# A change to a kernel

A Trainium2 kernel in Tile for eight cores. Each change is traced through the code before it is run; then its result is given, and at the end why.

## The inputs

From the reference program:

~~~python
D_MODEL = 1024
BATCH = 1
SEQ = 1024
DEPTH = 1
CONV_DIM = D_MODEL
CONV_KERNEL = 31
POOL_DIM = D_MODEL
POOL_WINDOWS = (2, 4, 8, 16)
N_POOL_GROUPS = len(POOL_WINDOWS)
POOL_GROUP_DIM = POOL_DIM // N_POOL_GROUPS
POOL_OUT_GROUP_DIM = D_MODEL // N_POOL_GROUPS
D_FF = 2816
FFN_KERNEL = 3
IN_COLS = 2 * CONV_DIM + POOL_DIM + 2 * D_MODEL
EPS = 1e-6
kernel_name = "hybrid_gated_conformer_pool_block"
_drawn_inputs = setup_float32
def setup_float32(seed: int = 0) -> dict:
    key = jax.random.key(0)
    ks = jax.random.split(key, 20)
    f32 = jnp.float32
    nrm = lambda k, shape: jax.random.normal(k, shape, f32)
    L, D = DEPTH, D_MODEL
    return {
        "x": nrm(ks[0], (BATCH, SEQ, D)),
        "w_in": nrm(ks[1], (L, D, IN_COLS)) * D ** -0.5,
        "b_in": nrm(ks[2], (L, IN_COLS)) * 0.02,
        "conv_dw_w": nrm(ks[3], (L, CONV_KERNEL, CONV_DIM)) * CONV_KERNEL ** -0.5,
        "conv_dw_b": nrm(ks[4], (L, CONV_DIM)) * 0.02,
        "conv_ln_g": 1.0 + 0.05 * nrm(ks[5], (L, CONV_DIM)),
        "conv_ln_b": 0.02 * nrm(ks[6], (L, CONV_DIM)),
        "conv_w_out": nrm(ks[7], (L, CONV_DIM, D)) * CONV_DIM ** -0.5,
        "pool_w": nrm(ks[8], (L, N_POOL_GROUPS, POOL_GROUP_DIM, POOL_OUT_GROUP_DIM)) * POOL_GROUP_DIM ** -0.5,
        "pool_scale": 1.0 + 0.05 * nrm(ks[9], (L, D)),
        "mix_w_out": nrm(ks[10], (L, D, D)) * D ** -0.5,
        "norm_mix": 1.0 + 0.05 * nrm(ks[11], (L, D)),
        "ffn_w_up": nrm(ks[12], (L, D, 2 * D_FF)) * D ** -0.5,
        "ffn_dw_w": nrm(ks[13], (L, FFN_KERNEL, 2 * D_FF)) * FFN_KERNEL ** -0.5,
        "ffn_dw_b": nrm(ks[14], (L, 2 * D_FF)) * 0.02,
        "ffn_w_down": nrm(ks[15], (L, D_FF, D)) * D_FF ** -0.5,
        "norm_ffn": 1.0 + 0.05 * nrm(ks[16], (L, D)),
        "norm_final": 1.0 + 0.05 * nrm(ks[17], (D,)),
    }
def setup_float32(seed=0):
    import zlib
    import numpy as np
    out = dict(_drawn_inputs(seed))
    spreads = {}
    factors = {'b_in': 6.445,
     'conv_dw_b': 4.413,
     'conv_ln_g': 2.858,
     'conv_ln_b': 8.0,
     'ffn_dw_b': 4.066,
     'pool_scale': 3.492,
     'norm_ffn': 2.711}
    for name, (base, spread) in spreads.items():
        noise = np.random.default_rng([zlib.crc32(name.encode()), seed]).standard_normal(out[name].shape)
        drawn = base * np.exp(spread * noise) if base else spread * noise
        out[name] = __import__('jax').numpy.asarray(drawn.astype(out[name].dtype))
    for name, factor in factors.items():
        out[name] = (out[name] * factor).astype(out[name].dtype)
    return out
def setup_inputs():
    return {k: jnp.asarray(v).astype(jnp.bfloat16) for k, v in setup_float32(0).items()}
~~~

## The kernel

This version passes the check below.

~~~python
import concourse.bass as bass
from concourse import mybir
from concourse.libnrt import CoreAddress, get_dma_mask_from_physical, logical_to_physical_core_id
BF = mybir.dt.bfloat16
F32 = mybir.dt.float32
ACT = mybir.ActivationFunctionType
ALU = mybir.AluOpType
ENG = mybir.EngineType
GROUPS = [list(range(8))]
EPS = 1e-6
T = 1024
D = 1024
KW = 31
NS = 36
FS = 352
KG = [(0,), (1,), (2, 3), (4, 5), (6, 7)]
KI = {k: (g, ks.index(k)) for g, ks in enumerate(KG) for k in ks}
FB = [(0, 128), (128, 128), (256, 96)]
MESH = ("core_a", "core_b", "hbm")
def input_shard_spec():
    return {
        "x": (None, MESH, None),
        "conv_dw_w": (None, None, MESH),
        "conv_dw_b": (None, MESH),
        "ffn_w_down": (None, MESH, None),
    }
def kernel(tc, ins, outs):
    with (
        tc.sbuf_pool(name="sb", bufs=1) as sb,
        tc.sbuf_pool(name="wk", bufs=2) as wk,
        tc.psum_pool(name="ps", bufs=8) as psp,
        tc.manual_schedule(),
    ):
        _body(tc, tc.nc, ins, outs[0], ins["x"][0], sb, wk, psp)
def _body(tc, nc, ins, out, x, sb, wk, psp):
    def bank(shape, name, dt=F32):
        return psp.tile(shape, dt, tag="ps", name=name)
    epsx = sb.tile([128, 2], F32, name="epsx")
    nc.vector.memset(epsx[:, 0:1], D * EPS)
    nc.vector.memset(epsx[:, 1:2], EPS)
    dum = sb.tile([128, 8], F32, name="dum")
    def preload(func, col, src=None):
        src = epsx[:, 0:1] if src is None else src
        p = src.shape[0]
        nc.scalar.activation(dum[0:p, col:col + 1], src, func, scale=0.0, bias=epsx[0:p, 0:1])
    xo = sb.tile([128, D], BF, name="xo")
    nc.sync.dma_start(out=xo[:], in_=x[:, :])
    va0 = sb.tile([8, 128], BF, name="va0")
    nc.scalar.dma_start(out=va0[:], in_=ins["norm_mix"][0].rearrange("(k p) -> k p", p=128))
    cw = sb.tile([KW, 128], BF, name="cw")
    nc.scalar.dma_start(out=cw[:], in_=ins["conv_dw_w"][0])
    preload(ACT.Sqrt, 0)
    wz = sb.tile([128, 512], BF, name="wz")
    nc.vector.memset(wz[:], 0.0)
    def keep_warm(n, name):
        pw = bank([128, 512], name)
        for _ in range(n):
            nc.tensor.matmul(pw[:], lhsT=wz[:, 0:128], rhs=wz[:], start=True, stop=True)
    keep_warm(7, "ps_k0")
    pid_s = nc.sync.partition_id()
    w_in = ins["w_in"][0].rearrange("(k p) n -> p k n", p=128)
    w_own = [sb.tile([128, 8, 128], BF, name=f"wown{j}") for j in range(3)]
    def load_w(j):
        nc.sync.dma_start(out=w_own[j][:], in_=w_in[:, :, bass.ds(pid_s * 128 + j * 1024, 128)])
    load_w(1)
    load_w(0)
    va1 = sb.tile([6, 128], BF, name="va1")
    b3 = ins["b_in"][0, 0:3072].rearrange("(j r p) -> j r p", r=8, p=128)
    b2 = ins["b_in"][0, 3072:5120].rearrange("(r j p) -> r j p", r=8, p=128)
    nc.sync.dma_start(out=va1[0:3, :], in_=b3[:, bass.ds(pid_s, 1), :].rearrange("j o p -> (j o) p"))
    nc.sync.dma_start(out=va1[3:5, :], in_=b2[bass.ds(pid_s, 1), :, :].rearrange("o j p -> (o j) p"))
    nc.sync.dma_start(out=va1[5:6, :], in_=ins["conv_dw_b"][:])
    ident = sb.tile([128, 128], BF, name="ident")
    nc.gpsimd.memset(ident[:], 0.0)
    nc.gpsimd.affine_select(
        out=ident[:], in_=ident[:], compare_op=ALU.not_equal, fill=1.0, base=0,
        pattern=[[-1, 128]], channel_multiplier=1,
    )
    ident32 = sb.tile([128, 128], BF, name="ident32")
    nc.vector.tensor_scalar_mul(ident32[:], ident[:], 32.0)
    identf = sb.tile([128, 128], F32, name="identf")
    nc.vector.tensor_copy(identf[:], ident[:])
    onesm = sb.tile([128, 128], BF, name="onesm")
    nc.vector.memset(onesm[:], 1.0 / 1024.0)
    onesf = sb.tile([128, 128], F32, name="onesf")
    nc.vector.memset(onesf[:], 1.0)
    nhalf = sb.tile([128, 2], F32, name="nhalf")
    nc.vector.memset(nhalf[:], -0.5)
    corr = sb.tile([128, 8, 4, 16], F32, name="corr")
    io = sb.tile([128, 16], F32, name="io")
    nc.gpsimd.iota(io[:], pattern=[[1, 16]], base=1, channel_multiplier=0, allow_small_or_imprecise_dtypes=True)
    nc.vector.memset(corr[:], 1.0)
    for g in range(4):
        w = float(2 << g)
        nc.vector.tensor_scalar(corr[:, 0, g, :], io[:], w, 1.0 / w, op0=ALU.min, op1=ALU.mult)
    nc.vector.reciprocal(corr[:, 0, :, :], corr[:, 0, :, :])
    pid_v = nc.vector.partition_id()
    cor = sb.tile([128, 4, 16], F32, name="cor")
    nc.vector.tensor_copy(cor[:], corr[:, bass.ds(pid_v, 1), :, :].rearrange("p o g t -> p (o g) t"))
    hT = [sb.tile([128, 8, len(ks), 128], BF, name=f"hT{g}", tag=f"hT{g}") for g, ks in enumerate(KG)]
    u_ph = sb.tile([128, 4, 256], BF, name="u_ph")
    u4 = sb.tile([128, 4, 264], BF, name="u4")
    nc.vector.memset(u4[:, :, 0:8], 0.0)
    snd_p = sb.tile([128, 8, 144], BF, name="snd_p")
    snd_u = sb.tile([128, 8, 128], BF, name="snd_u")
    snd_g = sb.tile([128, 8, 2, 128], BF, name="snd_g", tag="go1")
    rcv_p = sb.tile([128, 8, 144], BF, name="rcv_p")
    rcv_u = sb.tile([128, 8, 128], BF, name="rcv_u")
    rcv_g = sb.tile([128, 8, 2, 128], BF, name="rcv_g", tag="pa1")
    nc.vector.memset(snd_p[:, 0, 0:16], 0.0)
    et = sb.tile([128, 4, NS, 32], BF, name="et", tag="et")
    va_t = sb.tile([128, 8], F32, name="va_t")
    va_b = sb.tile([128, 6], F32, name="va_b")
    def to_columns(dst, src, n):
        pt = bank([128, 64], "ps_t", BF)
        nc.tensor.transpose(pt[:, 0:n], src[0:n, :], ident[0:n, 0:n])
        nc.vector.tensor_copy(dst[:, 0:n], pt[:, 0:n])
    def norm_send(cc, src, ssum, rest, gcol, hs, dst, sems, nm, after=lambda: None):
        sr = sb.tile([128, 2], F32, name=f"sr{nm}")
        nc.scalar.activation(sr[:, 0:1], ssum, ACT.Sqrt, bias=rest)
        after()
        nc.vector.reciprocal(sr[:, 1:2], sr[:, 0:1])
        dt = sb.tile([128, 128], BF, name=f"diag{nm}")
        nc.vector.tensor_scalar_mul(dt[:], ident32[:], sr[:, 1:2])
        pss = []
        for ks in KG:
            ps = bank([128, 2, 128], "ps_x")
            for i, k in enumerate(ks):
                nc.tensor.matmul(
                    ps[:, i, :], lhsT=src[:, 128 * k:128 * k + 128], rhs=dt[:], start=True, stop=True
                )
            pss.append(ps)
        for g, ks in enumerate(KG):
            for i, k in enumerate(ks):
                if g % 2 == 0:
                    nc.vector.tensor_scalar_mul(hs[g][:, i, :], pss[g][:, i, :], gcol(k))
                else:
                    nc.scalar.activation(hs[g][:, i, :], pss[g][:, i, :], ACT.Copy, scale=gcol(k))
            cc.remote_dma_broadcast_einops(
                dst[g][:], hs[g][:], remote_sem=sems[g], repeat="R p k t -> S p R k t"
            )
        for g in range(len(KG)):
            cc.wait_inc(sems[g], 16, acquire=[dst[g][:]])
    def rhs_h(k, h):
        return hT[KI[k][0]][:, 4 * h:4 * h + 4, KI[k][1], :]
    def proj(lhs, h, name):
        ps = bank([128, 512], name)
        for k in range(8):
            nc.tensor.matmul(ps[:], lhsT=lhs(k), rhs=rhs_h(k, h), start=(k == 0), stop=(k == 7))
        return ps
    def uout(h, pg, pv):
        sg = wk.tile([128, 512], BF, name="sg", tag="sg")
        nc.scalar.activation(sg[:], pg[:], ACT.Sigmoid, bias=va_b[:, 1:2])
        nc.vector.scalar_tensor_tensor(
            out=u_ph[:, :, 128 * h:128 * h + 128].rearrange("p q m -> p m q"),
            in0=pv[:].rearrange("p (m q) -> p m q", q=4), scalar=va_b[:, 0:1],
            in1=sg[:].rearrange("p (m q) -> p m q", q=4), op0=ALU.add, op1=ALU.mult,
        )
    cwr = sb.tile([KW, 4, 4, 32], BF, name="cwr")
    nc.vector.tensor_copy(
        cwr[:], cw[:].rearrange("k (g c) -> k g c", g=4).unsqueeze(2).to_broadcast([KW, 4, 4, 32])
    )
    rev = sb.tile([KW, 39], BF, name="rev")
    nc.gpsimd.memset(rev[:], 0.0)
    nc.gpsimd.affine_select(
        out=rev[:], in_=rev[:], compare_op=ALU.not_equal, fill=1.0, base=-33,
        pattern=[[1, 39]], channel_multiplier=1,
    )
    mk = sb.tile([128, 32], BF, name="mk")
    nc.gpsimd.tensor_tensor(mk[:], ident[:, 0:32], ident[:, 32:64], ALU.add)
    nc.gpsimd.tensor_tensor(mk[:], mk[:], ident[:, 64:96], ALU.add)
    nc.gpsimd.tensor_tensor(mk[:], mk[:], ident[:, 96:128], ALU.add)
    def build_taps():
        ps = bank([128, 4, 39], "ps_w")
        for g in range(4):
            nc.tensor.matmul(
                ps[:, g, :], lhsT=cwr[:, g, :, :].rearrange("k q c -> k (q c)"), rhs=rev[:],
                start=True, stop=True,
            )
        wt = sb.tile([128, 4, NS], F32, name="wt")
        for q in range(4):
            sl = slice(32 * q, 32 * q + 32)
            nc.vector.tensor_copy(wt[sl, :, :], ps[sl, :, 3 - q:39 - q])
        for g in range(4):
            nc.gpsimd.tensor_tensor(
                et[:, g, :, :], mk[:].unsqueeze(1).to_broadcast([128, NS, 32]),
                wt[:, g, :].unsqueeze(2).to_broadcast([128, NS, 32]), ALU.mult,
            )
    def shuffle_in(h):
        ps = bank([128, 4, 128], "ps_si")
        for g in range(4):
            for q in range(4):
                nc.tensor.matmul(
                    ps[32 * q:32 * q + 32, g, :], lhsT=ident[:, 32 * g:32 * g + 32],
                    rhs=u_ph[:, q, 128 * h:128 * h + 128], start=True, stop=True, skip_group_check=True,
                )
        nc.vector.tensor_copy(u4[:, 0:2, 8 + 128 * h:136 + 128 * h], ps[:, 0:2, :])
        nc.scalar.copy(u4[:, 2:4, 8 + 128 * h:136 + 128 * h], ps[:, 2:4, :])
    def conv(h):
        ps = bank([128, 4, 128], "ps_c")
        for g in range(4):
            for j in range(9):
                nc.tensor.matmul(
                    ps[:, g, :], lhsT=et[:, g, 4 * j:4 * j + 4, :].rearrange("p s c -> p (s c)"),
                    rhs=u4[:, g, 8 + 128 * h - j:136 + 128 * h - j], start=(j == 0), stop=(j == 8),
                )
        y4 = wk.tile([128, 4, 128], BF, name="y4", tag="y4")
        nc.vector.tensor_copy(y4[:, 0:2, :], ps[:, 0:2, :])
        nc.scalar.copy(y4[:, 2:4, :], ps[:, 2:4, :])
        return y4
    def shuffle_out(h, y4):
        ps = bank([128, 4, 128], "ps_so")
        for p in range(4):
            for g in range(4):
                nc.tensor.matmul(
                    ps[32 * g:32 * g + 32, p, :], lhsT=ident[:, 32 * p:32 * p + 32],
                    rhs=y4[:, g, :], start=True, stop=True, skip_group_check=True,
                )
        dst = snd_u[:, 4 * h:4 * h + 4, :].rearrange("c s (m p) -> c (s m) p", p=4)
        src = ps[:].rearrange("c p m -> c m p")
        if h == 0:
            nc.vector.tensor_scalar_add(dst, src, va_b[:, 5:6])
        else:
            nc.scalar.activation(dst, src, ACT.Identity, bias=va_b[:, 5:6])
    sums = []
    def pool_sum(g):
        prev = sums[g - 1] if g else rcv_p
        sh = 1 << g
        n = 8 - 2 * g
        lo = 2 * sh - 1
        cur = sb.tile([128, n, 144], F32, name=f"sum{g}", tag=f"sum{g}")
        off = 0 if g == 0 else 2
        nc.gpsimd.tensor_tensor(
            cur[:, :, lo:144], prev[:, off:off + n, lo:144], prev[:, off:off + n, lo - sh:144 - sh], ALU.add
        )
        sums.append(cur)
    def pool_fix():
        for g in range(4):
            nc.gpsimd.tensor_tensor(
                sums[g][:, 0:2, 16:32], sums[g][:, 0:2, 16:32],
                cor[:, g, :].unsqueeze(1).to_broadcast([128, 2, 16]), ALU.mult
            )
    def pool_out(g):
        nc.vector.scalar_tensor_tensor(
            out=pooled[:, 2 * g:2 * g + 2, :], in0=sums[g][:, 0:2, 16:144], scalar=1.0 / (2 << g),
            in1=rcv_p[:, 2 * g:2 * g + 2, 16:144], op0=ALU.mult, op1=ALU.subtract,
        )
    with tc.collective(
        replica_groups=GROUPS, shared_outs=[t[:] for t in hT] + [rcv_p[:], rcv_u[:], rcv_g[:]], sems=8
    ) as cc:
        selz = sb.tile([128, 200], BF, name="selz")
        nc.vector.memset(selz[:], 0.0)
        nc.vector.tensor_tensor(selz[:, 67:131:4], mk[:, 0:16], mk[:, 16:32], ALU.add)
        four = sb.tile([32, 128], BF, name="four")
        nc.gpsimd.memset(four[:], 1.0)
        for base, step, chan in ((0, 1, -4), (3, -1, 4)):
            nc.gpsimd.affine_select(
                out=four[:], in_=four[:], compare_op=ALU.is_ge, fill=0.0, base=base,
                pattern=[[step, 128]], channel_multiplier=chan,
            )
        to_columns(va_t, va0, 8)
        ss = sb.tile([128, 1], F32, name="ss")
        junk = wk.tile([128, D], BF, name="junk", tag="junk")
        nc.scalar.activation(junk[:], xo[:], ACT.Square, accum_out=ss[:])
        hs0 = [sb.tile([128, len(ks), 128], BF, name=f"hsa{g}", tag=f"hs{g}") for g, ks in enumerate(KG)]
        norm_send(cc, xo, ss[:], epsx[:, 0:1], lambda k: va_t[:, k:k + 1], hs0, hT, cc.sems[0:5], "a")
        preload(ACT.Sigmoid, 1, hs0[3][:, 1, 0:1])
        keep_warm(3, "ps_k1")
        pgv = [[bank([128, 512], "ps_gv") for h in range(2)] for j in range(2)]
        for k in range(8):
            for j in (1, 0):
                for h in range(2):
                    nc.tensor.matmul(
                        pgv[j][h][:], lhsT=w_own[j][:, k, :], rhs=rhs_h(k, h), start=(k == 0), stop=(k == 7)
                    )
            if k == 2:
                to_columns(va_b, va1, 6)
                build_taps()
                pk = bank([128, 128], "ps_t")
                nc.tensor.matmul(pk[:], lhsT=four[:], rhs=four[:], start=True, stop=True)
                blk = sb.tile([128, 128], F32, name="blk")
                nc.vector.tensor_copy(blk[:], pk[:])
        vb = sb.tile([24, 128], BF, name="vb")
        w_gab = sb.tile([128, 8, 256], BF, name="w_gab", tag="go0")
        w_p = sb.tile([128, 4, 2, 256], BF, name="w_p", tag="pa0")
        ps_b = sb.tile([128, D], BF, name="ps_b")
        w_u = sb.tile([128, 8, 2, FS], BF, name="w_u")
        w_d = sb.tile([128, 3, D], BF, name="w_d")
        vf = sb.tile([4, 2, FS], BF, name="vf")
        gfr = sb.tile([128, 256], BF, name="gfr")
        nc.vector.tensor_copy(w_own[2][0:1, 0, 0:1], hT[4][0:1, 7, 1, 0:1])
        load_w(2)
        nc.sync.dma_start(out=w_gab[:], in_=w_in[:, :, bass.ds(pid_s * 256 + 3072, 256)])
        for i, n in enumerate(("conv_ln_g", "conv_ln_b", "norm_ffn")):
            nc.sync.dma_start(out=vb[8 * i:8 * i + 8, :], in_=ins[n][0].rearrange("(k p) -> k p", p=128))
        def load_full(t, name, parts, which):
            v = ins[name][0].rearrange("(k p) n -> p k n", p=128)
            n = 8 // parts
            for h in which:
                nc.sync.dma_start(out=t[:, n * h:n * h + n, :], in_=v[:, n * h:n * h + n, :])
        nc.sync.dma_start(out=w_p[:], in_=ins["pool_w"][0].rearrange("g (k p) n -> p g k n", p=128))
        nc.sync.dma_start(out=ps_b[:], in_=ins["pool_scale"][0:1, :].to_broadcast([128, D]))
        w_o = sb.tile([128, 8, D], BF, name="w_o", tag="w_o")
        load_full(w_o, "conv_w_out", 4, range(4))
        w_m = sb.tile([128, 8, D], BF, name="w_m", tag="w_m")
        for j in range(2):
            nc.sync.dma_start(out=vf[0:3, j, :], in_=ins["ffn_dw_w"][0, :, bass.ds(pid_s * FS + 2816 * j, FS)])
            nc.sync.dma_start(out=vf[3:4, j, :], in_=ins["ffn_dw_b"][:, bass.ds(pid_s * FS + 2816 * j, FS)])
        for e in range(4):
            nc.sync.dma_start(
                out=gfr[e:128:4, :],
                in_=ins["norm_final"][256 * e:256 * e + 256].unsqueeze(0).to_broadcast([32, 256]),
            )
        def load_ffn():
            up_v = ins["ffn_w_up"][0].rearrange("(k p) n -> p k n", p=128)
            for k in range(0, 8, 2):
                for j in range(2):
                    nc.sync.dma_start(
                        out=w_u[:, k:k + 2, j, :], in_=up_v[:, k:k + 2, bass.ds(pid_s * FS + 2816 * j, FS)]
                    )
            wd_v = ins["ffn_w_down"][0]
            nc.sync.dma_start(out=w_d[:, 0:2, :], in_=wd_v[0:256, :].rearrange("(k p) n -> p k n", p=128))
            nc.sync.dma_start(out=w_d[0:96, 2, :], in_=wd_v[256:352, :])
        for h in range(2):
            uout(h, pgv[1][h], pgv[0][h])
        pp0 = proj(lambda k: w_own[2][:, k, :], 0, "ps_p")
        shuffle_in(0)
        vb_t = sb.tile([128, 24], F32, name="vb_t")
        to_columns(vb_t, vb, 24)
        vb_c = sb.tile([128, 24], BF, name="vb_c")
        nc.vector.tensor_copy(vb_c[:], vb_t[:])
        lnw = sb.tile([128, 2, 8, 128], BF, name="lnw")
        nc.gpsimd.tensor_copy(
            lnw[:].rearrange("p a k t -> p (a k) t"), vb_c[:, 0:16].unsqueeze(2).to_broadcast([128, 16, 128])
        )
        nc.scalar.activation(
            snd_p[:, 0:4, 16:144], pp0[:].rearrange("p (s t) -> p s t", s=4), ACT.Identity, bias=va_b[:, 2:3]
        )
        pp1 = proj(lambda k: w_own[2][:, k, :], 1, "ps_p")
        shuffle_in(1)
        nc.scalar.activation(
            snd_p[:, 4:8, 16:144], pp1[:].rearrange("p (s t) -> p s t", s=4), ACT.Identity, bias=va_b[:, 2:3]
        )
        nc.vector.tensor_copy(snd_p[:, 1:8, 0:16], snd_p[:, 0:7, 128:144])
        cc.remote_dma_broadcast_einops(
            rcv_p[:], snd_p[:], remote_sem=cc.sems[5], rearrange="R p S f -> S p R f"
        )
        cc.wait_inc(cc.sems[5], 16, acquire=[rcv_p[:]])
        y0 = conv(0)
        y1 = conv(1)
        def gab(j, h):
            ps = proj(lambda k: w_gab[:, k, 128 * j:128 * j + 128], h, "ps_g")
            nc.scalar.activation(
                snd_g[:, 4 * h:4 * h + 4, j, :], ps[:].rearrange("p (s t) -> p s t", s=4),
                ACT.Sigmoid, bias=va_b[:, 3 + j:4 + j],
            )
        shuffle_out(0, y0)
        shuffle_out(1, y1)
        cc.remote_dma_broadcast_einops(
            rcv_u[:], snd_u[:], remote_sem=cc.sems[6], rearrange="R p S f -> S p R f"
        )
        cc.wait_inc(cc.sems[6], 16, acquire=[rcv_u[:]])
        pool_sum(0)
        pool_sum(1)
        gab(0, 0)
        nc.vector.tensor_tensor(
            w_p[:], w_p[:],
            ps_b[:].rearrange("p (g n) -> p g n", g=4).unsqueeze(2).to_broadcast([128, 4, 2, 256]), ALU.mult,
        )
        sq = sb.tile([128, 8, 128], BF, name="sq", tag="sq")
        nc.vector.tensor_tensor(sq[:], rcv_u[:], rcv_u[:], ALU.mult)
        nc.vector.tensor_copy(w_m[0:1, 0, 0:1], rcv_u[0:1, 0, 0:1])
        load_full(w_m, "mix_w_out", 4, range(4))
        pmean = bank([128, 128], "ps_s")
        pst = bank([128, 2], "ps_s")
        for k in range(8):
            nc.tensor.matmul(pmean[:], lhsT=onesm[:], rhs=rcv_u[:, k, :], start=(k == 0), stop=(k == 7))
        for k in range(8):
            nc.tensor.matmul(
                pst[:, 0:1], lhsT=rcv_u[:, k, :], rhs=onesm[:, 0:1], start=(k == 0), stop=(k == 7)
            )
        cen = sb.tile([128, 8, 128], BF, name="cen")
        nc.vector.tensor_tensor(
            cen[:], rcv_u[:], pmean[:].unsqueeze(1).to_broadcast([128, 8, 128]), ALU.subtract
        )
        nc.vector.tensor_tensor(cen[:], cen[:], lnw[:, 0, :, :], ALU.mult)
        gab(0, 1)
        for k in range(8):
            nc.tensor.matmul(pst[:, 1:2], lhsT=sq[:, k, :], rhs=onesm[:, 0:1], start=(k == 0), stop=(k == 7))
        st = sb.tile([128, 6], F32, name="st")
        nc.vector.tensor_copy(st[:, 0:2], pst[:])
        nc.vector.tensor_tensor(st[:, 2:3], st[:, 0:1], st[:, 0:1], ALU.mult)
        nc.vector.tensor_tensor(st[:, 3:4], st[:, 1:2], st[:, 2:3], ALU.subtract)
        nc.vector.tensor_scalar(st[:, 3:4], st[:, 3:4], 0.0, EPS, op0=ALU.max, op1=ALU.add)
        nc.gpsimd.tensor_tensor(st[:, 4:5], st[:, 3:4], nhalf[:, 0:1], ALU.pow)
        pool_sum(2)
        pool_sum(3)
        pool_fix()
        dln = sb.tile([128, 128], F32, name="dln")
        nc.vector.tensor_scalar_mul(dln[:], identf[:], st[:, 4:5])
        gab(1, 0)
        pln = bank([128, 128], "ps_l")
        nc.tensor.matmul(pln[:], lhsT=onesf[:], rhs=dln[:], start=True, stop=True)
        z = sb.tile([128, 8, 128], BF, name="z")
        sz = sb.tile([128, 8, 128], BF, name="sz", tag="sz")
        def silu_in(h):
            c = slice(4 * h, 4 * h + 4)
            nc.vector.tensor_tensor(
                z[:, c, :], cen[:, c, :], pln[:].unsqueeze(1).to_broadcast([128, 4, 128]), ALU.mult
            )
            nc.vector.tensor_tensor(z[:, c, :], z[:, c, :], lnw[:, 1, c, :], ALU.add)
            nc.scalar.activation(sz[:, c, :], z[:, c, :], ACT.Sigmoid)
        silu_in(0)
        gab(1, 1)
        silu_in(1)
        cc.remote_dma_broadcast_einops(
            rcv_g[:], snd_g[:], remote_sem=cc.sems[7], rearrange="R p S j f -> S p R j f"
        )
        cc.wait_inc(cc.sems[7], 16, acquire=[rcv_g[:]])
    for h in range(2):
        c = slice(4 * h, 4 * h + 4)
        nc.vector.tensor_tensor(z[:, c, :], z[:, c, :], sz[:, c, :], ALU.mult)
    pooled = sb.tile([128, 8, 128], BF, name="pooled")
    for g in range(4):
        pool_out(g)
    nc.vector.tensor_copy(w_u[0:1, 0, 0, 0:1], rcv_g[0:1, 0, 0, 0:1])
    load_ffn()
    EB = [(0, 512), (512, 896), (896, 1024)]
    pm = [bank([128, b - a], "ps_m") for a, b in EB]
    for e, (a, b) in enumerate(EB):
        nc.tensor.matmul(pm[e][:], lhsT=ident[:], rhs=xo[:, a:b], start=True, stop=False, skip_group_check=True)
    gv = rcv_g[:].rearrange("p r j t -> p (r j) t")
    mg = sb.tile([128, 8, 128], BF, name="mg")
    pa = [bank([128, 4, 128], "ps_a") for _ in range(2)]
    def conv_out(q, kh):
        for oo in range(4):
            o = 4 * q + oo
            for k in range(4 * kh, 4 * kh + 4):
                nc.tensor.matmul(
                    pa[q][:, oo, :], lhsT=w_o[:, k, 128 * o:128 * o + 128], rhs=z[:, k, :],
                    start=(k == 0 and oo == 0), stop=(k == 7), skip_group_check=True,
                )
    def gate_a(q):
        t1 = wk.tile([128, 4, 128], BF, name="t1", tag="t1")
        nc.vector.tensor_tensor(t1[:], pa[q][:], gv[:, 4 * q:4 * q + 4, :], ALU.mult)
        return t1
    def pool_mm(q):
        pb = bank([128, 4, 128], "ps_b")
        for oo in range(4):
            o = 4 * q + oo
            g = o // 2
            for k in range(2):
                nc.tensor.matmul(
                    pb[:, oo, :], lhsT=w_p[:, g, k, 128 * (o % 2):128 * (o % 2) + 128],
                    rhs=pooled[:, 2 * g + k, :], start=(k == 0), stop=(k == 1),
                )
        t2 = wk.tile([128, 4, 128], BF, name="t2", tag="t2")
        nc.vector.tensor_tensor(t2[:], pb[:], gv[:, 8 + 4 * q:12 + 4 * q, :], ALU.mult)
        return t2
    conv_out(0, 0)
    conv_out(1, 0)
    conv_out(0, 1)
    t1a = gate_a(0)
    t2a, t2b = pool_mm(0), pool_mm(1)
    nc.vector.tensor_tensor(mg[:, 0:4, :], t1a[:], t2a[:], ALU.add)
    conv_out(1, 1)
    t1b = gate_a(1)
    nc.vector.tensor_tensor(mg[:, 4:8, :], t1b[:], t2b[:], ALU.add)
    preload(ACT.Sqrt, 2, sz[:, 7, 0:1])
    for kh in range(2):
        for e, (a, b) in enumerate(EB):
            for k in range(4 * kh, 4 * kh + 4):
                nc.tensor.matmul(
                    pm[e][:], lhsT=mg[:, k, :], rhs=w_m[:, k, a:b],
                    start=False, stop=(k == 7), skip_group_check=True,
                )
    x1 = sb.tile([128, D], F32, name="x1", tag="f4")
    x1r = sb.tile([128, 4, 256], F32, name="x1r", tag="sum0")
    x1b = sb.tile([128, D], BF, name="x1b")
    s2 = sb.tile([128, 4], F32, name="s2")
    def sumsq(e):
        a, b = EB[e]
        junk = wk.tile([128, D], BF, name="junk2", tag="junk")
        nc.scalar.activation(junk[:, 0:b - a], pm[e][:], ACT.Square, accum_out=s2[:, e:e + 1])
    sumsq(0)
    nc.vector.tensor_copy(x1b[:, 0:512], pm[0][:])
    sumsq(1)
    nc.vector.tensor_scalar(s2[:, 3:4], s2[:, 0:1], s2[:, 1:2], D * EPS, op0=ALU.add, op1=ALU.add)
    sumsq(2)
    hg = [sb.tile([128, 8, len(ks), 128], BF, name=f"hg{g}", tag=f"xg{g}") for g, ks in enumerate(KG)]
    hs1 = [sb.tile([128, len(ks), 128], BF, name=f"hsb{g}", tag=f"hs{g}") for g, ks in enumerate(KG)]
    def x1b_rest():
        nc.scalar.copy(x1b[:, 896:1024], pm[2][:])
        nc.scalar.copy(x1b[:, 512:896], pm[1][:])
    with tc.collective(replica_groups=GROUPS, shared_outs=[t[:] for t in hg], sems=5) as cc:
        norm_send(
            cc, x1b, s2[:, 2:3], s2[:, 3:4], lambda k: vb_t[:, 16 + k:17 + k], hs1, hg, cc.sems, "b",
            after=x1b_rest,
        )
    pt = bank([128, 6, 4], "ps_t", BF)
    vf_t = sb.tile([128, 6, 4], F32, name="vf_t")
    for f in range(3):
        f0, fm = FB[f]
        for j in range(2):
            nc.tensor.transpose(pt[0:fm, 2 * f + j, :], vf[:, j, f0:f0 + fm], ident[0:4, 0:4])
    nc.vector.tensor_copy(vf_t[:, 0:4, :], pt[:, 0:4, :])
    nc.vector.tensor_copy(vf_t[0:96, 4:6, :], pt[0:96, 4:6, :])
    preload(ACT.Gelu_apprx_tanh, 3, hs1[3][:, 1, 0:1])
    nc.vector.tensor_copy(x1[:, 0:512], pm[0][:])
    for e in (1, 2):
        nc.scalar.copy(x1[:, EB[e][0]:EB[e][1]], pm[e][:])
    x1d = nc.dram_tensor("x1d", [128, D], F32)
    nc.sync.dma_start(out=x1d[:, :], in_=x1[:])
    nc.sync.dma_start(out=x1r[:], in_=x1d[:, :].flatten().rearrange("(q p f) -> p q f", q=4, p=128))
    act = sb.tile([128, 3, 8, 8, 16], BF, name="act", tag="et")
    ub6 = sb.tile([128, 6, 2 + T], BF, name="ub6", tag="w_o")
    ub = [[ub6[:, 3 * j + f, :] for f in range(3)] for j in range(2)]
    for j in range(2):
        for f in range(3):
            nc.gpsimd.memset(ub[j][f][:, 0:2], 0.0)
    def up_mm(ps, j, f, h, k):
        f0, fm = FB[f]
        nc.tensor.matmul(
            ps[0:fm, :], lhsT=w_u[:, k, j, f0:f0 + fm], rhs=hg[KI[k][0]][:, 4 * h:4 * h + 4, KI[k][1], :],
            start=(k == 0), stop=(k == 7),
        )
    def conv3(ps, j, f, h, parts):
        fm = FB[f][1]
        t0 = 512 * h
        col = lambda q: vf_t[0:fm, 2 * f + j, q:q + 1]
        b = ub[j][f]
        y = wk.tile([128, 512], F32, name="y", tag="y", bufs=3)
        yb = wk.tile([128, 512], BF, name="yb", tag="yb", bufs=4)
        n = 512 // parts
        for c0 in range(0, 512, n):
            c = slice(c0, c0 + n)
            nc.scalar.copy(b[0:fm, 2 + t0 + c0:2 + t0 + c0 + n], ps[0:fm, c])
            nc.scalar.activation(y[0:fm, c], ps[0:fm, c], ACT.Identity, scale=col(2), bias=col(3))
            nc.vector.scalar_tensor_tensor(
                out=y[0:fm, c], in0=b[0:fm, 1 + t0 + c0:1 + t0 + c0 + n], scalar=col(1), in1=y[0:fm, c],
                op0=ALU.mult, op1=ALU.add,
            )
            nc.vector.scalar_tensor_tensor(
                out=yb[0:fm, c], in0=b[0:fm, t0 + c0:t0 + c0 + n], scalar=col(0), in1=y[0:fm, c],
                op0=ALU.mult, op1=ALU.add,
            )
        done[j, f, h] = yb
    order = [(j, f, h) for f in range(3) for h in range(2) for j in range(2)]
    first = order[:3]
    done = {}
    pss = {g: bank([128, 512], "ps_u") for g in first}
    for k in range(8):
        for g in first:
            up_mm(pss[g], *g, k)
    ges = {}
    def gelu(f, h):
        fm = FB[f][1]
        ges[f, h] = wk.tile([128, 512], BF, name="ge", tag="ge")
        nc.scalar.activation(ges[f, h][0:fm, :], done[0, f, h][0:fm, :], ACT.Gelu_apprx_tanh)
    def gate(f, h):
        fm = FB[f][1]
        eng = nc.vector if (f, h) == (2, 1) else nc.gpsimd
        eng.tensor_tensor(
            act[0:fm, f, :, 4 * h:4 * h + 4, :].rearrange("p m s i -> p s m i"),
            ges[f, h][0:fm, :].rearrange("p (s m i) -> p s m i", s=4, i=16),
            done[1, f, h][0:fm, :].rearrange("p (s m i) -> p s m i", s=4, i=16), ALU.mult,
        )
    for g in order:
        if g not in pss:
            pss[g] = bank([128, 512], "ps_u")
            for k in range(8):
                up_mm(pss[g], *g, k)
        conv3(pss[g], *g, 2 if g[1:] == (2, 1) else 1)
        if g[0] == 1:
            gelu(*g[1:])
            gate(*g[1:])
    got = [sb.tile([128, 2, D], BF, name=f"got{m}", tag=f"xg{m}" if m > 1 else f"go{m}") for m in range(4)]
    fin = sb.tile([128, 4, 8, 256], BF, name="fin", tag="w_m")
    s3 = sb.tile([128, 4, 4], F32, name="s3")
    out_v = out[0].flatten().rearrange("(R q p f) -> q p R f", q=4, p=128, f=256)
    part = [sb.tile([128, 2, D], BF, name=f"part{m}", tag=f"hT{m}" if m > 1 else f"pa{m}") for m in range(4)]
    with tc.collective(
        replica_groups=GROUPS, shared_outs=[g[:] for g in got] + [fin[:]], sems=8
    ) as cc:
        pd = {}
        x2s = {}
        def down(m, e, fs):
            if (m, e) not in pd:
                pd[m, e] = bank([128, 512], "ps_d")
            for f in fs:
                fm = FB[f][1]
                nc.tensor.matmul(
                    pd[m, e][:], lhsT=act[0:fm, f, m, :, :].rearrange("p s i -> p (s i)"),
                    rhs=w_d[0:fm, f, 512 * e:512 * e + 512], start=(f == 0), stop=(f == 2),
                )
        def push(m):
            q = m // 2
            nc.vector.tensor_copy(part[q][:, m % 2, 0:512], pd[m, 0][:])
            nc.scalar.copy(part[q][:, m % 2, 512:1024], pd[m, 1][:])
            cc.remote_dma_broadcast_einops(
                got[q][:, m % 2, :], part[q][:, m % 2, :], remote_sem=cc.sems[q],
                rearrange="R (S j) e -> S (R j) e",
            )
            if m % 2 == 1:
                cc.wait_inc(cc.sems[q], 32, acquire=[got[q][:]])
        def total(q):
            pz = bank([128, 256], "ps_z")
            for e in range(4):
                for m in range(2):
                    o = 67 - 64 * m - e
                    nc.tensor.matmul(
                        pz[:], lhsT=selz[:, o:o + 128], rhs=got[q][:, m, 256 * e:256 * e + 256],
                        start=(e == 0 and m == 0), stop=(e == 3 and m == 1),
                    )
            x2 = wk.tile([128, 256], F32, name="x2", tag="x2")
            nc.vector.tensor_tensor(x2[:], pz[:], x1r[:, q, :], ALU.add)
            junk = wk.tile([128, 256], BF, name="junk3", tag="junk3")
            nc.scalar.activation(junk[:], x2[:], ACT.Square, accum_out=s3[:, q, 0:1])
            x2s[q] = x2
        def norm_out(q):
            x2 = x2s[q]
            pn = bank([128, 1], "ps_n")
            nc.tensor.matmul(
                pn[:], lhsT=blk[:], rhs=s3[:, q, 0:1], start=True, stop=True
            )
            nc.scalar.activation(s3[:, q, 1:2], pn[:], ACT.Sqrt, scale=1.0 / D, bias=epsx[:, 1:2])
            nc.vector.reciprocal(s3[:, q, 2:3], s3[:, q, 1:2])
            yo = wk.tile([128, 256], BF, name="yo", tag="yo")
            nc.vector.scalar_tensor_tensor(
                out=yo[:], in0=x2[:], scalar=s3[:, q, 2:3], in1=gfr[:], op0=ALU.mult, op1=ALU.mult
            )
            for arm in tc.SwitchCoreId([ENG.Pool, ENG.SP], n=128):
                rank, node = arm.logical % 8, arm.node_id_4
                first = logical_to_physical_core_id(arm.logical - rank, node)
                to = CoreAddress.from_physical(first)
                cc.remote_dma(
                    fin[:, q, rank, :], yo[:], remote_sem=cc.sems[4 + q], pid=to.pnc, routing_id=to.rid,
                    dma_engine_mask=get_dma_mask_from_physical(arm.pa.phys, first),
                )
                if rank == 0:
                    total = sum(
                        get_dma_mask_from_physical(logical_to_physical_core_id(arm.logical + r, node), first).bit_count()
                        for r in range(8)
                    )
                    cc.wait_inc(cc.sems[4 + q], total, acquire=[fin[:, q, :, :]])
                    nc.sync.dma_start(out=out_v[q], in_=fin[:, q, :, :])
        for m in range(3):
            for e in range(2):
                down(m, e, (0, 1))
        for m in range(8):
            for e in range(2):
                down(m, e, (0, 1, 2) if m >= 3 else (2,))
                if (m, e) == (7, 0):
                    total(2)
            push(m)
            if m == 1:
                preload(ACT.Sqrt, 4)
            elif m == 4:
                total(0)
            elif m == 5:
                norm_out(0)
                total(1)
            elif m == 6:
                norm_out(1)
        norm_out(2)
        total(3)
        norm_out(3)
~~~

## The check

Each version is built for the chip and then run in the instruction-level simulator with its race detector on. The run must end, and the outputs must be finite and agree with the reference within bounds. A version can fail by a data race, a semaphore race, a deadlock, NaN or inf, wrong values, a read of memory that it has not written, or a refusal by the build. The simulator fills memory that was never written with NaN and refuses most reads of bytes that still belong to an earlier tile. Tile gives a tile its slot at its first write; tiles of one tag take their slots in the order in which the code first writes them, while other ready work may be reordered; a deadlock over slots is found when the kernel is built.

## Change 1, to the kernel above

~~~diff
--- before.py
+++ after.py
@@ -22,17 +22,24 @@
         "x": (None, MESH, None),
         "conv_dw_w": (None, None, MESH),
         "conv_dw_b": (None, MESH),
-        "ffn_w_down": (None, MESH, None),
     }
 def kernel(tc, ins, outs):
     with (
         tc.sbuf_pool(name="sb", bufs=1) as sb,
         tc.sbuf_pool(name="wk", bufs=2) as wk,
-        tc.psum_pool(name="ps", bufs=8) as psp,
         tc.manual_schedule(),
     ):
-        _body(tc, tc.nc, ins, outs[0], ins["x"][0], sb, wk, psp)
-def _body(tc, nc, ins, out, x, sb, wk, psp):
+        steps = _body(tc, tc.nc, ins, outs[0], ins["x"][0], sb, wk)
+        next(steps)
+        with tc.psum_pool(name="ps", bufs=8) as psp:
+            steps.send((psp, None))
+        with tc.psum_pool(name="pacc", bufs=1) as pacc, tc.psum_pool(name="ps2", bufs=5) as psp:
+            try:
+                steps.send((psp, pacc))
+            except StopIteration:
+                pass
+def _body(tc, nc, ins, out, x, sb, wk):
+    psp, pacc = yield
     def bank(shape, name, dt=F32):
         return psp.tile(shape, dt, tag="ps", name=name)
     epsx = sb.tile([128, 2], F32, name="epsx")
@@ -98,7 +105,7 @@
     cor = sb.tile([128, 4, 16], F32, name="cor")
     nc.vector.tensor_copy(cor[:], corr[:, bass.ds(pid_v, 1), :, :].rearrange("p o g t -> p (o g) t"))
     hT = [sb.tile([128, 8, len(ks), 128], BF, name=f"hT{g}", tag=f"hT{g}") for g, ks in enumerate(KG)]
-    u_ph = sb.tile([128, 4, 256], BF, name="u_ph")
+    u_ph = sb.tile([128, 4, 256], BF, name="u_ph", tag="u_ph")
     u4 = sb.tile([128, 4, 264], BF, name="u4")
     nc.vector.memset(u4[:, :, 0:8], 0.0)
     snd_p = sb.tile([128, 8, 144], BF, name="snd_p")
@@ -248,16 +255,6 @@
     with tc.collective(
         replica_groups=GROUPS, shared_outs=[t[:] for t in hT] + [rcv_p[:], rcv_u[:], rcv_g[:]], sems=8
     ) as cc:
-        selz = sb.tile([128, 200], BF, name="selz")
-        nc.vector.memset(selz[:], 0.0)
-        nc.vector.tensor_tensor(selz[:, 67:131:4], mk[:, 0:16], mk[:, 16:32], ALU.add)
-        four = sb.tile([32, 128], BF, name="four")
-        nc.gpsimd.memset(four[:], 1.0)
-        for base, step, chan in ((0, 1, -4), (3, -1, 4)):
-            nc.gpsimd.affine_select(
-                out=four[:], in_=four[:], compare_op=ALU.is_ge, fill=0.0, base=base,
-                pattern=[[step, 128]], channel_multiplier=chan,
-            )
         to_columns(va_t, va0, 8)
         ss = sb.tile([128, 1], F32, name="ss")
         junk = wk.tile([128, D], BF, name="junk", tag="junk")
@@ -276,18 +273,13 @@
             if k == 2:
                 to_columns(va_b, va1, 6)
                 build_taps()
-                pk = bank([128, 128], "ps_t")
-                nc.tensor.matmul(pk[:], lhsT=four[:], rhs=four[:], start=True, stop=True)
-                blk = sb.tile([128, 128], F32, name="blk")
-                nc.vector.tensor_copy(blk[:], pk[:])
         vb = sb.tile([24, 128], BF, name="vb")
         w_gab = sb.tile([128, 8, 256], BF, name="w_gab", tag="go0")
         w_p = sb.tile([128, 4, 2, 256], BF, name="w_p", tag="pa0")
         ps_b = sb.tile([128, D], BF, name="ps_b")
         w_u = sb.tile([128, 8, 2, FS], BF, name="w_u")
-        w_d = sb.tile([128, 3, D], BF, name="w_d")
         vf = sb.tile([4, 2, FS], BF, name="vf")
-        gfr = sb.tile([128, 256], BF, name="gfr")
+        gfr = sb.tile([128, D], BF, name="gfr")
         nc.vector.tensor_copy(w_own[2][0:1, 0, 0:1], hT[4][0:1, 7, 1, 0:1])
         load_w(2)
         nc.sync.dma_start(out=w_gab[:], in_=w_in[:, :, bass.ds(pid_s * 256 + 3072, 256)])
@@ -306,11 +298,7 @@
         for j in range(2):
             nc.sync.dma_start(out=vf[0:3, j, :], in_=ins["ffn_dw_w"][0, :, bass.ds(pid_s * FS + 2816 * j, FS)])
             nc.sync.dma_start(out=vf[3:4, j, :], in_=ins["ffn_dw_b"][:, bass.ds(pid_s * FS + 2816 * j, FS)])
-        for e in range(4):
-            nc.sync.dma_start(
-                out=gfr[e:128:4, :],
-                in_=ins["norm_final"][256 * e:256 * e + 256].unsqueeze(0).to_broadcast([32, 256]),
-            )
+        nc.sync.dma_start(out=gfr[:], in_=ins["norm_final"][:].unsqueeze(0).to_broadcast([128, D]))
         def load_ffn():
             up_v = ins["ffn_w_up"][0].rearrange("(k p) n -> p k n", p=128)
             for k in range(0, 8, 2):
@@ -318,9 +306,6 @@
                     nc.sync.dma_start(
                         out=w_u[:, k:k + 2, j, :], in_=up_v[:, k:k + 2, bass.ds(pid_s * FS + 2816 * j, FS)]
                     )
-            wd_v = ins["ffn_w_down"][0]
-            nc.sync.dma_start(out=w_d[:, 0:2, :], in_=wd_v[0:256, :].rearrange("(k p) n -> p k n", p=128))
-            nc.sync.dma_start(out=w_d[0:96, 2, :], in_=wd_v[256:352, :])
         for h in range(2):
             uout(h, pgv[1][h], pgv[0][h])
         pp0 = proj(lambda k: w_own[2][:, k, :], 0, "ps_p")
@@ -425,8 +410,9 @@
         pool_out(g)
     nc.vector.tensor_copy(w_u[0:1, 0, 0, 0:1], rcv_g[0:1, 0, 0, 0:1])
     load_ffn()
+    psp, pacc = yield
     EB = [(0, 512), (512, 896), (896, 1024)]
-    pm = [bank([128, b - a], "ps_m") for a, b in EB]
+    pm = [pacc.tile([128, b - a], F32, name=f"ps_m{e}") for e, (a, b) in enumerate(EB)]
     for e, (a, b) in enumerate(EB):
         nc.tensor.matmul(pm[e][:], lhsT=ident[:], rhs=xo[:, a:b], start=True, stop=False, skip_group_check=True)
     gv = rcv_g[:].rearrange("p r j t -> p (r j) t")
@@ -472,10 +458,8 @@
             for k in range(4 * kh, 4 * kh + 4):
                 nc.tensor.matmul(
                     pm[e][:], lhsT=mg[:, k, :], rhs=w_m[:, k, a:b],
-                    start=False, stop=(k == 7), skip_group_check=True,
-                )
-    x1 = sb.tile([128, D], F32, name="x1", tag="f4")
-    x1r = sb.tile([128, 4, 256], F32, name="x1r", tag="sum0")
+                    start=False, stop=False, skip_group_check=True,
+                )
     x1b = sb.tile([128, D], BF, name="x1b")
     s2 = sb.tile([128, 4], F32, name="s2")
     def sumsq(e):
@@ -506,13 +490,23 @@
     nc.vector.tensor_copy(vf_t[:, 0:4, :], pt[:, 0:4, :])
     nc.vector.tensor_copy(vf_t[0:96, 4:6, :], pt[0:96, 4:6, :])
     preload(ACT.Gelu_apprx_tanh, 3, hs1[3][:, 1, 0:1])
-    nc.vector.tensor_copy(x1[:, 0:512], pm[0][:])
-    for e in (1, 2):
-        nc.scalar.copy(x1[:, EB[e][0]:EB[e][1]], pm[e][:])
-    x1d = nc.dram_tensor("x1d", [128, D], F32)
-    nc.sync.dma_start(out=x1d[:, :], in_=x1[:])
-    nc.sync.dma_start(out=x1r[:], in_=x1d[:, :].flatten().rearrange("(q p f) -> p q f", q=4, p=128))
-    act = sb.tile([128, 3, 8, 8, 16], BF, name="act", tag="et")
+    wd_v = ins["ffn_w_down"][0].rearrange("(r f) n -> f r n", f=FS)
+    w_d0 = [sb.tile([128, len(ks), D], BF, name=f"wd0{g}", tag=f"hT{g}") for g, ks in enumerate(KG)]
+    w_d1 = sb.tile([128, 8, D], BF, name="wd1", tag="w_m")
+    w_d2 = sb.tile([128, 8, D], BF, name="wd2")
+    nc.vector.tensor_copy(w_d0[0][0:1, 0, 0:1], hg[4][0:1, 7, 1, 0:1])
+    for g, ks in enumerate(KG):
+        nc.sync.dma_start(out=w_d0[g][:], in_=wd_v[0:128, ks[0]:ks[-1] + 1, :])
+    for r in range(0, 8, 4):
+        nc.sync.dma_start(out=w_d1[:, r:r + 4, :], in_=wd_v[128:256, r:r + 4, :])
+    for r in range(0, 8, 4):
+        nc.sync.dma_start(out=w_d2[0:96, r:r + 4, :], in_=wd_v[256:352, r:r + 4, :])
+    def wd(f, r, a, b):
+        if f == 0:
+            return w_d0[KI[r][0]][:, KI[r][1], a:b]
+        return w_d1[:, r, a:b] if f == 1 else w_d2[0:96, r, a:b]
+    act = [sb.tile([128, 8, 128], BF, name=f"act{f}", tag=("sq", "sz", "u_ph")[f]) for f in range(3)]
+    acts = [sb.tile([128, 8, 128], BF, name=f"acts{f}", tag=("go0", "go1", "pa1")[f]) for f in range(3)]
     ub6 = sb.tile([128, 6, 2 + T], BF, name="ub6", tag="w_o")
     ub = [[ub6[:, 3 * j + f, :] for f in range(3)] for j in range(2)]
     for j in range(2):
@@ -546,7 +540,7 @@
             )
         done[j, f, h] = yb
     order = [(j, f, h) for f in range(3) for h in range(2) for j in range(2)]
-    first = order[:3]
+    first = order[:5]
     done = {}
     pss = {g: bank([128, 512], "ps_u") for g in first}
     for k in range(8):
@@ -561,107 +555,78 @@
         fm = FB[f][1]
         eng = nc.vector if (f, h) == (2, 1) else nc.gpsimd
         eng.tensor_tensor(
-            act[0:fm, f, :, 4 * h:4 * h + 4, :].rearrange("p m s i -> p s m i"),
-            ges[f, h][0:fm, :].rearrange("p (s m i) -> p s m i", s=4, i=16),
-            done[1, f, h][0:fm, :].rearrange("p (s m i) -> p s m i", s=4, i=16), ALU.mult,
-        )
-    for g in order:
-        if g not in pss:
-            pss[g] = bank([128, 512], "ps_u")
-            for k in range(8):
-                up_mm(pss[g], *g, k)
-        conv3(pss[g], *g, 2 if g[1:] == (2, 1) else 1)
-        if g[0] == 1:
-            gelu(*g[1:])
-            gate(*g[1:])
-    got = [sb.tile([128, 2, D], BF, name=f"got{m}", tag=f"xg{m}" if m > 1 else f"go{m}") for m in range(4)]
-    fin = sb.tile([128, 4, 8, 256], BF, name="fin", tag="w_m")
-    s3 = sb.tile([128, 4, 4], F32, name="s3")
-    out_v = out[0].flatten().rearrange("(R q p f) -> q p R f", q=4, p=128, f=256)
-    part = [sb.tile([128, 2, D], BF, name=f"part{m}", tag=f"hT{m}" if m > 1 else f"pa{m}") for m in range(4)]
+            act[f][0:fm, 4 * h:4 * h + 4, :].rearrange("p s t -> p (s t)"),
+            ges[f, h][0:fm, :], done[1, f, h][0:fm, :], ALU.mult,
+        )
+    fin = sb.tile([128, 2, 8, 512], BF, name="fin", tag="w_o")
+    s3 = sb.tile([128, 6], F32, name="s3")
     with tc.collective(
-        replica_groups=GROUPS, shared_outs=[g[:] for g in got] + [fin[:]], sems=8
+        replica_groups=GROUPS, shared_outs=[t[:] for t in acts] + [fin[:]], sems=5
     ) as cc:
-        pd = {}
-        x2s = {}
-        def down(m, e, fs):
-            if (m, e) not in pd:
-                pd[m, e] = bank([128, 512], "ps_d")
-            for f in fs:
-                fm = FB[f][1]
-                nc.tensor.matmul(
-                    pd[m, e][:], lhsT=act[0:fm, f, m, :, :].rearrange("p s i -> p (s i)"),
-                    rhs=w_d[0:fm, f, 512 * e:512 * e + 512], start=(f == 0), stop=(f == 2),
-                )
-        def push(m):
-            q = m // 2
-            nc.vector.tensor_copy(part[q][:, m % 2, 0:512], pd[m, 0][:])
-            nc.scalar.copy(part[q][:, m % 2, 512:1024], pd[m, 1][:])
-            cc.remote_dma_broadcast_einops(
-                got[q][:, m % 2, :], part[q][:, m % 2, :], remote_sem=cc.sems[q],
-                rearrange="R (S j) e -> S (R j) e",
-            )
-            if m % 2 == 1:
-                cc.wait_inc(cc.sems[q], 32, acquire=[got[q][:]])
-        def total(q):
-            pz = bank([128, 256], "ps_z")
-            for e in range(4):
-                for m in range(2):
-                    o = 67 - 64 * m - e
+        for g in order:
+            if g not in pss:
+                pss[g] = bank([128, 512], "ps_u")
+                for k in range(8):
+                    up_mm(pss[g], *g, k)
+            conv3(pss[g], *g, 2 if g[1:] == (2, 1) else 1)
+            if g[0] == 1:
+                gelu(*g[1:])
+                gate(*g[1:])
+                f, h = g[1:]
+                if h == 1:
+                    fm = FB[f][1]
+                    cc.remote_dma_broadcast_einops(
+                        acts[f][0:fm], act[f][0:fm], remote_sem=cc.sems[f], rearrange="R p S f -> S p R f"
+                    )
+        for f in range(3):
+            cc.wait_inc(cc.sems[f], 16, acquire=[acts[f][:]])
+        preload(ACT.Sqrt, 4, act[2][0:96, 7, 0:1])
+        x2g = sb.tile([128, D], F32, name="x2g", tag="pa0")
+        yo = sb.tile([128, D], BF, name="yo", tag="xg2")
+        for f in range(3):
+            fm = FB[f][1]
+            for e, (a, b) in enumerate(EB):
+                for r in range(8):
                     nc.tensor.matmul(
-                        pz[:], lhsT=selz[:, o:o + 128], rhs=got[q][:, m, 256 * e:256 * e + 256],
-                        start=(e == 0 and m == 0), stop=(e == 3 and m == 1),
+                        pm[e][:], lhsT=acts[f][0:fm, r, :], rhs=wd(f, r, a, b),
+                        start=False, stop=(f == 2 and r == 7), skip_group_check=True,
                     )
-            x2 = wk.tile([128, 256], F32, name="x2", tag="x2")
-            nc.vector.tensor_tensor(x2[:], pz[:], x1r[:, q, :], ALU.add)
-            junk = wk.tile([128, 256], BF, name="junk3", tag="junk3")
-            nc.scalar.activation(junk[:], x2[:], ACT.Square, accum_out=s3[:, q, 0:1])
-            x2s[q] = x2
-        def norm_out(q):
-            x2 = x2s[q]
-            pn = bank([128, 1], "ps_n")
-            nc.tensor.matmul(
-                pn[:], lhsT=blk[:], rhs=s3[:, q, 0:1], start=True, stop=True
-            )
-            nc.scalar.activation(s3[:, q, 1:2], pn[:], ACT.Sqrt, scale=1.0 / D, bias=epsx[:, 1:2])
-            nc.vector.reciprocal(s3[:, q, 2:3], s3[:, q, 1:2])
-            yo = wk.tile([128, 256], BF, name="yo", tag="yo")
-            nc.vector.scalar_tensor_tensor(
-                out=yo[:], in0=x2[:], scalar=s3[:, q, 2:3], in1=gfr[:], op0=ALU.mult, op1=ALU.mult
-            )
-            for arm in tc.SwitchCoreId([ENG.Pool, ENG.SP], n=128):
-                rank, node = arm.logical % 8, arm.node_id_4
-                first = logical_to_physical_core_id(arm.logical - rank, node)
-                to = CoreAddress.from_physical(first)
-                cc.remote_dma(
-                    fin[:, q, rank, :], yo[:], remote_sem=cc.sems[4 + q], pid=to.pnc, routing_id=to.rid,
-                    dma_engine_mask=get_dma_mask_from_physical(arm.pa.phys, first),
-                )
+                if f == 2:
+                    junk = wk.tile([128, D], BF, name="junk3", tag="junk")
+                    nc.scalar.activation(junk[:, 0:b - a], pm[e][:], ACT.Square, accum_out=s3[:, e:e + 1])
+                    if e < 2:
+                        nc.vector.tensor_tensor(x2g[:, a:b], pm[e][:], gfr[:, a:b], ALU.mult)
+                    if e == 1:
+                        nc.vector.tensor_scalar(
+                            s3[:, 3:4], s3[:, 0:1], s3[:, 1:2], D * EPS, op0=ALU.add, op1=ALU.add
+                        )
+        nc.scalar.activation(s3[:, 4:5], s3[:, 2:3], ACT.Sqrt, bias=s3[:, 3:4])
+        nc.vector.reciprocal(s3[:, 5:6], s3[:, 4:5])
+        nc.vector.tensor_scalar_mul(s3[:, 5:6], s3[:, 5:6], 32.0)
+        nc.scalar.activation(yo[:, 0:512], x2g[:, 0:512], ACT.Copy, scale=s3[:, 5:6])
+        nc.vector.tensor_scalar_mul(yo[:, 512:896], x2g[:, 512:896], s3[:, 5:6])
+        nc.vector.scalar_tensor_tensor(
+            out=yo[:, 896:1024], in0=pm[2][:], scalar=s3[:, 5:6], in1=gfr[:, 896:1024], op0=ALU.mult, op1=ALU.mult
+        )
+        for arm in tc.SwitchCoreId([ENG.Pool, ENG.SP], n=128):
+            rank, node = arm.logical % 8, arm.node_id_4
+            first = logical_to_physical_core_id(arm.logical - rank, node)
+            to = CoreAddress.from_physical(first)
+            for c in range(2):
+                cols = slice(512 * c, 512 * c + 512)
                 if rank == 0:
-                    total = sum(
-                        get_dma_mask_from_physical(logical_to_physical_core_id(arm.logical + r, node), first).bit_count()
-                        for r in range(8)
+                    nc.sync.dma_start(out=out[0, 0:128, cols], in_=yo[:, cols])
+                else:
+                    cc.remote_dma(
+                        fin[:, c, rank, :], yo[:, cols], remote_sem=cc.sems[3 + c], pid=to.pnc, routing_id=to.rid,
+                        dma_engine_mask=get_dma_mask_from_physical(arm.pa.phys, first),
                     )
-                    cc.wait_inc(cc.sems[4 + q], total, acquire=[fin[:, q, :, :]])
-                    nc.sync.dma_start(out=out_v[q], in_=fin[:, q, :, :])
-        for m in range(3):
-            for e in range(2):
-                down(m, e, (0, 1))
-        for m in range(8):
-            for e in range(2):
-                down(m, e, (0, 1, 2) if m >= 3 else (2,))
-                if (m, e) == (7, 0):
-                    total(2)
-            push(m)
-            if m == 1:
-                preload(ACT.Sqrt, 4)
-            elif m == 4:
-                total(0)
-            elif m == 5:
-                norm_out(0)
-                total(1)
-            elif m == 6:
-                norm_out(1)
-        norm_out(2)
-        total(3)
-        norm_out(3)
+            if rank == 0:
+                arrivals = sum(
+                    get_dma_mask_from_physical(logical_to_physical_core_id(arm.logical + r, node), first).bit_count()
+                    for r in range(1, 8)
+                )
+                rows = out[0, 128:1024, :].rearrange("(R p) n -> p R n", p=128)
+                for c in range(2):
+                    cc.wait_inc(cc.sems[3 + c], arrivals, acquire=[fin[:, c, :, :]])
+                    nc.sync.dma_start(out=rows[:, :, 512 * c:512 * c + 512], in_=fin[:, c, 1:8, :])
~~~

### Trace

1. The hunks, in order.
- `ffn_w_down` loses its shard entry. PSUM becomes `ps` (8 banks), then `pacc` (1) plus `ps2` (5), handed to a generator `_body`.
- `u_ph` gets a tag. `selz`, `four`, `blk` and `w_d` go. `gfr` becomes `[128, 1024]`.
- `pm` moves to `pacc`, and its mix matmuls lose the stop flag. `x1`, `x1r` and `x1d` go.
- `w_d0` takes tags `hT0..4`, `w_d1` takes `w_m`, and `w_d2` is new.
- `act` takes `sq`, `sz`, `u_ph`. `acts` takes `go0`, `go1`, `pa1`. `fin` takes `w_o`.
- `first` becomes five banks. The last collective opens before the conv3 loop and has 5 semaphores.
- The down product, final norm and output gather are rewritten.

2. Generator. `next(steps)` stops at the first `psp, pacc = yield`. The first `send` runs to the second yield, and the second runs to the end, where `StopIteration` is caught. `bank` reads `psp` through its closure, so after the second yield it allocates from `ps2`. Does a tile of the old pool cross over? `pgv`, `pmean`, `pst` and `pln` are all read for the last time before the second yield. None is named later.

3. PSUM count. `pm[0..2]` are 2048, 1536 and 512 bytes, one bank each under names `ps_m0..2`, so 3 + 5 = 8. Peaks in `ps2`: `pa` 2 + `pb` 2 = 4; `norm_send` 5 `ps_x`; `pt` 1; then five `ps_u`. The sixth `ps_u`, for (1,1,0), comes in the loop after five `conv3` calls have been issued, and the first of those frees a bank. No cycle arises here.

4. Accumulation in `pm`. The identity matmul with `start=True` sets the bits of all its columns. The mix matmuls add. `sumsq`, `x1b` and the rest only read. The down matmuls use `start=False`, and nothing else shares the banks, so no `first_mm` clears them. The Trainium skill's PSUM page says a synchronised read in the middle of a group is allowed, and that ScalarE and VectorE accesses leave the bits alone. The sum x + mix + ffn is therefore kept in fp32, which replaces `x1` and `x1r`.

5. Down product indices. `wd_v[f, r, n]` is row 352r + f. Core r holds up columns from `pid_s * FS`, so its features match. `act[f][:, 4h:4h+4, :]` is token block s of half h, which matches the order of `hg`. "R p S f -> S p R f" gives core S the block `acts[f][p, R, t]`. Then `lhsT=acts[f][0:fm, r, :]` with `wd(f, r, a, b)`:
- f=0, r=0 reads `w_d0[0][:, 0]`;
- f=0, r=5 reads `w_d0[3][:, 1]`;
- f=2, r=7 reads `w_d2[0:96, 7]`.
Both operands cover `0:fm`, 96 partitions for f=2. Rows 96..127 of `acts[2]` and `w_d2` are never read. Output shapes are `[128, b-a]` with b-a at most 512.

6. Weight loads. The copy from `hg[4]` into `w_d0[0]` holds only the first load back, and the others follow it on SP. `hT` was last read by `gab(1, 1)`, and `w_m` by the mix matmuls, both earlier in the code. Each `w_d0[g]` has the shape of its slot: 2048 or 4096 bytes.

7. Space, per partition.
- Constants through `cor`: 14192. `hT` 16384, `u_ph` 2048, `u4` 2112, sends and receives 16896, `et` 9216: 60848 so far.
- Small tiles through `hs`: about 4400. `vb`, `go0`, `pa0`: 8448. `ps_b`, `w_u`, `vf`, `gfr`: 16768. `w_o` and `w_m`: 32768. About 123200.
- `vb_t`, `vb_c`, `lnw`, `sq`, `cen`, `dln`, `z`, `sz`: 12944. Sums 11520. `pooled`, `mg`, `x1b`: 6144. `xg` 16384, `vf_t` 96, `w_d2` 16384. About 186700.
- `wk`: junk 4096, sg, y4, t1 and ge 2048 each, y 6144, yb 4096: 22528.
About 209250, plus a few hundred bytes of padding. The Trainium skill's SBUF page gives about 208 KiB usable, 212992 bytes. It fits, with some 3 KiB left.

8. Tags. `fin` is 2·8·512·2 = 16384 bytes, as is `w_o`; `x2g` is 4096 in `pa0`; `yo` is 2048 in `xg2`, whose `hg` holder is read only by `up_mm`. `act` is 2048 in each slot; the earlier `sz` is last read by `preload(..., sz[:, 7, 0:1])`. The holders of `go0`, `go1` and `pa1` are last read before the collective opens.

9. `fin` against `ub6`, both on `w_o`. `fin` is named in `shared_outs` when the collective opens, but `ub6` is still written and read by `conv3` inside it. Would a claim of `fin` at entry wait for accesses that follow it? If so, the chain closes: a gate on Pool behind the readiness signal holds `yb` slots, and `conv3` needs them. The printed lines put the first write to `fin` in the `remote_dma` at the end, after every `conv3`, and a slot is taken at the first write. Where the readiness signal for `fin` is issued is not printed. This stays an open risk.

10. Could a peer reach core 0's `fin` while `ub6` is in use? A peer forms `yo` only after `cc.wait_inc(cc.sems[2], 16, ...)`, which needs core 0's f=2 send. That send follows both gates of f=2 and, through `yb`, the last `conv3` reads of `ub6`. The order holds by data.

11. Semaphores. `sems[0..2]` each take one broadcast and wait for 16, as `sems[5]` does in the first collective. The f=2 send covers 96 partitions; its increment is not printed. `sems[3]` and `sems[4]` each take seven senders, and `arrivals` sums the masks of r = 1..7 while rank 0 sends nothing. Rank 0 reads `fin[:, c, 1:8, :]` only, so slot 0 is never read. Its own rows go to `out[0, 0:128]`, and the others to rows 128..1023. No bytes overlap.

12. Norm. `s3[:, 3:4]` is s0 + s1 + D·EPS, the Sqrt adds s2, and the reciprocal times 32 is 1/sqrt(mean + EPS). `x2g` covers columns 0..895, and the last 128 come from `pm[2]`. Each VectorE instruction has at most one PSUM tensor input. The Square and the multiply on one bank use two engines, and Tile serialises same-bank pairs. `gfr` is filled over all 1024 columns.

13. Gate operands: `ges`, `done` and `act` are all in SBUF, so Pool is legal. `preload(ACT.Sqrt, 4, act[2][0:96, 7, 0:1])` reads written rows, with `dum[0:96]`.

14. Weighing. Values, banks, space and counts close. The riskiest new access is `fin` on `ub6`'s slot. It closes by the first write standing in the last `remote_dma`, behind `cc.wait_inc(cc.sems[f], 16, ...)`. If entry itself claims the slot, the build would find a deadlock, which is the main alternative. The forecast is a pass with that reservation.

Verdict before the run: it passes the check (chance of passing: 62 in 100).

### Result

The version deadlocked.

~~~text
concourse.bass_interp.DeadlockException: Deadlock detected!
Tile fin_925 (needed by I-927, InstRemoteDMABroadcastHostgenTriggerAnt from kernel.py::563) is waiting for a slot of tag 'w_o' of pool 'sb' (bufs=1); all of that tag's slots are held by ub6_873.
Tile ge_981 (needed by I-982, InstActivation from kernel.py::553) is waiting for a slot of tag 'ge' (without tag= or offset=, a tile's tag is its name) of pool 'wk' (bufs=2); all of that tag's slots are held by ge_941, ge_956.
Tile ps_u_1070 (needed by I-1071, InstMatmult from kernel.py::517) is waiting for a slot of tag 'ps' of pool 'ps2' (bufs=5); all of that tag's slots are held by ps_u_1018, ps_u_1033, ps_u_1051, ps_u_984, ps_u_999.
If the tiles on a line above must be live at the same time, raise bufs= for their tag or give some of them another tag.
Core 0, ins I-928, InstRegisterAlu from kernel.py::563 deadlocked waiting for instruction I-927, InstRemoteDMABroadcastHostgenTriggerAnt from kernel.py::563 to start in instruction I-928
Core 0, ins I-943, InstTensorTensor from kernel.py::557 deadlocked waiting for instruction I-928, InstRegisterAlu from kernel.py::563 to start in instruction I-943
Core 0, ins I-958, InstTensorTensor from kernel.py::557 deadlocked waiting for instruction I-943, InstTensorTensor from kernel.py::557 to start in instruction I-958
Core 0, ins I-959, InstRemoteDMABroadcastHostgenTriggerAnt from kernel.py::578 deadlocked waiting for instruction I-943, InstTensorTensor from kernel.py::557 to complete in instruction I-959
Core 0, ins I-959, InstRemoteDMABroadcastHostgenTriggerAnt from kernel.py::578 deadlocked waiting for instruction I-958, InstTensorTensor from kernel.py::557 to complete in instruction I-959
Core 0, ins I-959, InstRemoteDMABroadcastHostgenTriggerAnt from kernel.py::578 deadlocked waiting for instruction I-927, InstRemoteDMABroadcastHostgenTriggerAnt from kernel.py::563 to complete in instruction I-959
[cut]
~~~

## Trying a fix

Step 9 found this risk. I-927 at line 563 needs `fin_925` on `w_o`, held by `ub6_873`; I-928 and the Pool gates I-943 and I-958 wait behind it. The `ge` and `ps_u` lines follow. `ub6` needs slots free throughout that collective.

~~~diff
--- before.py
+++ after.py
@@ -508,6 +508,6 @@
     act = [sb.tile([128, 8, 128], BF, name=f"act{f}", tag=("sq", "sz", "u_ph")[f]) for f in range(3)]
     acts = [sb.tile([128, 8, 128], BF, name=f"acts{f}", tag=("go0", "go1", "pa1")[f]) for f in range(3)]
-    ub6 = sb.tile([128, 6, 2 + T], BF, name="ub6", tag="w_o")
-    ub = [[ub6[:, 3 * j + f, :] for f in range(3)] for j in range(2)]
+    ubs = [sb.tile([128, n, 2 + T], BF, name=f"ubs{n}", tag=t) for n, t in ((4, "et"), (2, "sum0"))]
+    ub = [[ubs[(3 * j + f) // 4][:, (3 * j + f) % 4, :] for f in range(3)] for j in range(2)]
     for j in range(2):
         for f in range(3):
~~~

`fin` then waits only for `conv_out`, which precedes the collective. Four rows take 8208 of the 9216 bytes of `et`, two take 4104 of the 4608 of `sum0`; no slot grows. Their old holders are last read by `conv` and `pool_out(0)`, both earlier. The remaining risk is what the deadlock hid: the 96-partition broadcast, the reads of `pm` inside an open group, and the final gather. A pass is more likely than not. Chance of passing: 77 in 100.

The patched version passed the check.

The run confirms that the version with `ub6` split over `et` and `sum0` passes whole; it was not run on a chip. The patch cures the fault, keeps the last collective whole, with the `conv3` loop inside it, and gives up no other part of the change. No run tested the two new slots apart. The printed lines show no other shared output whose slot has a holder used inside the collective, so nothing else needs mending.

## Why change 1 failed

Opening a collective claims a slot for each tile in `shared_outs`, ahead of the first remote write into it; the message shows this, since the instruction that needs `fin` comes from the opening statement. In the starting kernel `fin` had tag `w_m`, whose holder was last read by the mix matmuls, and its collective opened after the `conv3` loop. In the change the signal waits for `ub6`, the Pool gates wait behind the signal and hold both `ge` slots, and the next gelu, I-982, waits for one of them, so the `conv3` calls that would release `ub6` never finish.

On a chip. The build stops while the instructions are being ordered, so no program exists and nothing reaches a chip.

The trace in hindsight. Step 9 found the place and asked the right question. It then leaned on "a slot is taken at the first write", taking that write to be the last `remote_dma`, and left the rest as "an open risk". The change had moved the `conv3` loop inside the collective while `fin` took the tag of `ub6`; pairing those two edits, with the Pool gates behind the signal, would have shown the cycle.

Step 3's "No cycle arises here" held only if `conv3` kept advancing. Step 10's order by data concerns peers' writes and answers nothing about the local claim. Step 14 repeated the false reading of step 9 ("It closes by the first write standing in the last `remote_dma`") and ranked the deadlock only as the alternative.

Step 7 omitted tag `t2`: two slots of 1024 bytes raise about 209250 to about 211300, leaving under 2 KiB, not 3. The patched version fills no more slots and passed, so this was no fault. Step 11's unprinted increment is 2 per sender, 16 in all.

To carry over. When a change moves work inside a `tc.collective`, or gives a shared output another tag, check each tile in `shared_outs`: if its slot's earlier holder is still used after the opening line, the entry signal waits for that holder. Then follow the Pool instructions queued behind the signal to see whether the holder's release depends on them.
